# A change to a kernel

A Trainium2 kernel in raw Bass. Each change is traced through the code before it is run; then its result is given, and at the end why.

## The inputs

From the reference program:

~~~python
D_MODEL = 1024
BATCH = 1
SEQ = 256
DEPTH = 2
N_MIXERS = 2
N_RWKV_LAYERS = (DEPTH + N_MIXERS - 1) // N_MIXERS
N_DIFF_LAYERS = DEPTH // N_MIXERS
NORM_EPS = 1e-6
RW_HEAD = 64
RW_HEADS = D_MODEL // RW_HEAD
RW_WIDTH = RW_HEADS * RW_HEAD
RW_N_PROJ = 4
RW_N_MIX = 6
DECAY_LORA = max(32, int(round(1.8 * D_MODEL ** 0.5 / 32)) * 32)
ICLR_LORA = max(32, int(round(1.8 * D_MODEL ** 0.5 / 32)) * 32)
GN_EPS = 64e-5
DA_HEADS = 8
DA_QK_DIM = D_MODEL // DA_HEADS // 2
DA_V_DIM = 2 * DA_QK_DIM
DA_WIDTH = DA_HEADS * DA_V_DIM
DA_SUBLN_EPS = 1e-5
ROPE_THETA = 10000.0
Q_BLOCK = 128
PLE_DIM = 256
N_A_LAYERS = DEPTH // 2
N_B_LAYERS = DEPTH - N_A_LAYERS
D_FF = 2816
FFN_HALF = 0.5
SSM_EXPAND = 2
SSM_D_INNER = SSM_EXPAND * D_MODEL
SSM_HEAD_DIM = 64
SSM_HEADS = SSM_D_INNER // SSM_HEAD_DIM
SSM_GROUPS = 4
SSM_STATE = 128
SSM_CONV = 4
SSM_CHUNK = 256
SSM_CONV_DIM = SSM_D_INNER + 2 * SSM_GROUPS * SSM_STATE
SSM_IN_DIM = SSM_D_INNER + SSM_CONV_DIM + SSM_HEADS
def setup_inputs(seed=0):
    out = dict(first_inputs(seed))
    for name, value in second_inputs(seed + 1).items():
        if name != "x":
            out[name + "_2"] = value
    return out
def setup_inputs(seed=0):
    import zlib
    import numpy as np
    out = dict(_drawn_inputs(seed))
    spreads = {}
    factors = {'rw_w1': 8.0,
     'rw_w2': 8.0,
     'rw_k_k': 2.859,
     'rw_ln_b': 4.516,
     'da_lq1': 5.737,
     'da_lk1': 8.0,
     'da_lq2': 4.596,
     'da_lk2': 7.792,
     'pe_norm': 3.29,
     'ssm_conv_b_2': 5.06,
     'kv_norm_2': 5.269,
     'k_norm_2': 8.0,
     'attn_norm_2': 8.0,
     'q_norm_2': 8.0,
     'sinks_2': 36.324}
    for name, (base, spread) in spreads.items():
        noise = np.random.default_rng([zlib.crc32(name.encode()), seed]).standard_normal(out[name].shape)
        drawn = base * np.exp(spread * noise) if base else spread * noise
        out[name] = __import__('jax').numpy.asarray(drawn.astype(out[name].dtype))
    for name, factor in factors.items():
        out[name] = (out[name] * factor).astype(out[name].dtype)
    return out
~~~

## The kernel

This version passes the check below. Parts that the changes do not touch are left out, as marked.

~~~python
from contextlib import ExitStack
import math
import numpy as np
import concourse.bass as bass
from concourse import mybir
F32 = mybir.dt.float32
F32R = mybir.dt.float32r
ALU = mybir.AluOpType
ACT = mybir.ActivationFunctionType
X = mybir.AxisListType.X
P = 128
T = 256
TT = T // P
D = 1024
# ... lines 15 to 17 left out
COLS = 512
# ... lines 19 to 22 left out
DECAY = math.exp(-0.5)
NEG = -1.0e30
LAMBDA_INIT = 0.8 - 0.6 * math.exp(-0.3)
# ... lines 26 to 31 stand in the diff
CONST_COLS = [
    ("ident", P),
# ... lines 34 to 36 left out
    ("level0_t", P),
# ... lines 38 to 44 stand in the diff
CONST_AT, N_CONST = {}, 0
# ... lines 46 to 48 left out
def constants():
# ... lines 50 to 59 left out
    sign = np.concatenate([-np.ones(half), np.ones(half)])[None, :]
    def tiles(x):
        return x.reshape(TT, P, 64).transpose(1, 0, 2).reshape(P, TT * 64)
    parts = {
        "ident": a == b, "flip": a + b == P - 1, "strict_incl": np.concatenate([a < b, a <= b], 1),
# ... lines 65 to 71 stand in the diff
    return np.ascontiguousarray(np.concatenate([parts[n].astype(f) for n, _ in CONST_COLS], 1))
def bias_picks():
    f = np.float32
    dist = np.arange(BIAS_N) - 127
    n = np.maximum(dist, 0)
# ... lines 77 to 83 left out
class Order:
    def __init__(self, eng, sem):
        self.eng, self.sem, self.n = eng, sem, 0
        self.last = None
    def step(self, ins):
        ins.then_inc(self.sem, 1)
# ... lines 90 to 96 stand in the diff
        self.slabs = []
        self.gemms = {}
# ... lines 99 to 106 left out
        self.gemms[name] = (first, len(self.slabs), COLS)
        for j in range(2):
            self.job(name, j)
    def gemm(self, name, w, k_tiles, c0, cols):
        first = len(self.slabs)
        for k0 in range(0, k_tiles, SLAB_K):
            kn = min(SLAB_K, k_tiles - k0)
            last = k0 + kn == k_tiles
# ... lines 115 to 118 left out
        self.gemms[name] = (first, len(self.slabs), cols)
# ... lines 120 to 171 left out
        elif s in ("ple0", "ple1"):
# ... lines 173 to 264 left out
ROW_SOURCES = {
    "rw": ["rw_norm", "rw_k_k", "rw_k_a", "rw_r_k", "rw_ln_w", "rw_ln_b"],
    "ple0": ["pe_norm0"], "ple1": ["pe_norm1"], "da": ["da_norm"], "final": ["final_norm"],
    "ffn0": ["ffn_norm0"], "ffn1": ["ffn_norm1"], "ffn2": ["ffn_norm2"], "ffn3": ["ffn_norm3"],
    "ssm": ["ssm_norm", "gate_norm0", "gate_norm1"], "kv": ["kv_norm"], "swa": ["attn_norm"],
}
def program(nc, A, out):
# ... lines 272 to 289 left out
    jobs, slabs, gemms = plan.jobs, plan.slabs, plan.gemms
    rows = [(s, r) for s in STAGES for r in ROW_SOURCES[s]]
    row_at = {key: n for n, key in enumerate(rows)}
    with ExitStack() as ctx:
        def sb(name, shape, dt=F32, scope=ctx):
            return scope.enter_context(nc.sbuf_tensor(name, shape, dt))
# ... lines 296 to 298 left out
        h = sb("h", [P, TT, D])
        xn = sb("xn", [P, TT, D])
        raw = sb("raw", [P, RAW_SLOTS, SLAB_K, COLS])
        w_hi = sb("w_hi", [P, PART_SLOTS, SLAB_K, COLS], F32R)
        w_lo = sb("w_lo", [P, PART_SLOTS, SLAB_K, COLS], F32R)
# ... lines 304 to 309 stand in the diff
        kv_k = sb("kv_k", [P, 2, T])
# ... lines 311 to 313 left out
        core = ExitStack()
# ... lines 315 to 320 left out
        rw = ExitStack()
        x_hi.append(sb("x_hi1", [P, KD, T], F32R, rw))
        x_lo.append(sb("x_lo1", [P, KD, T], F32R, rw))
        rw_r = sb("rw_r", [P, TT, D], scope=rw)
        rw_k = sb("rw_k", [P, TT, D], scope=rw)
        rw_v = sb("rw_v", [P, TT, D], scope=rw)
        rw_gate = sb("rw_gate", [P, TT, D], scope=rw)
# ... lines 328 to 335 stand in the diff
        hstat = sb("hstat", [P, 3, TT, 16], scope=rw)
        mu = sb("mu", [P, 6, KD], scope=rw)
        xn_ch = rw_gate[:, :, :].rearrange("p t (k c) -> p (t k) c", c=T)
# ... lines 339 to 344 stand in the diff
        rw.close()
# ... lines 346 to 350 left out
        g_tok = sb("g_tok", [P, 2, TT, COLS], scope=ff)
        silu = sb("silu", [P, TT, COLS], scope=ff)
        bias = sb("bias", [P, 16, T], scope=ff)
# ... lines 354 to 368 left out
        k_tmp = sb("k_tmp", [P, TT, 2, 2, 64], scope=sw)
        v_tmp = sb("v_tmp", [P, TT, P], scope=sw)
# ... lines 371 to 392 left out
        da = ExitStack()
        q_tok = sb("q_tok", [P, TT, D], scope=da)
        k_tok = sb("k_tok", [P, TT, D], scope=da)
        v_tok = sb("v_tok", [P, TT, D], scope=da)
        gate = sb("gate", [P, TT, D], scope=da)
# ... lines 398 to 404 stand in the diff
        sm = sb("sm", [P, 8 * TT, 8], scope=da)
        lq = sb("lq", [P, 4, 64], scope=da)
        lam = sb("lam", [P, 6], scope=da)
        subln = sb("subln", [P, P], scope=da)
        da_stat = sb("da_stat", [P, 2, 16], scope=da)
# ... lines 410 to 416 left out
        ld_const, ld_mu, ld_lora, ld_p = sem("ld_const"), sem("ld_mu"), sem("ld_lora"), sem("ld_p")
# ... lines 418 to 427 left out
        vec_step, act_step, pool_step = sem("vec_step"), sem("act_step"), sem("pool_step")
        stored = sem("stored")
        named = {}
        def event(*name):
            key = "_".join(map(str, name))
            if key not in named:
                named[key] = sem(key)
            return named[key]
        def ready(eng, *name):
            eng.wait_ge(psum_ready, jobs[name] + 1)
        def consumed(eng, *name):
            j = jobs[name]
            eng.wait_ge(bank_free[j % BANKS], j // BANKS + 1)
        def B(*name):
            return bank[jobs[name] % BANKS]
        def frees(ins, *name):
            ins.then_inc(bank_free[jobs[name] % BANKS], 1)
        def slab_released(eng, n):
            kind, what = slabs[n][5]
            if kind == "job":
                eng.wait_ge(psum_ready, jobs[what] + 1)
            else:
                eng.wait_ge(slab_used, what)
        def C(name, part=slice(0, P)):
            lo_, hi_ = CONST_AT[name]
            return const[part, lo_:hi_]
        ident = C("ident")
        stage_before = dict(zip(STAGES[1:], STAGES))
        def h_done(eng, s):
            if s is None:
                eng.wait_ge(ld_const, 32)
            elif s == "rw":
                consumed(eng, (s, "o", 1), TT - 1)
            elif s in ("ple0", "ple1"):
                eng.wait_ge(event(s, "added"), 2 * TT)
# ... lines 463 to 469 stand in the diff
                consumed(eng, s, "turn", 3)
        turned_no = {}
        for name in jobs:
            if name[1] in ("turn", "turn_p", "gt") and name[0] != "rw":
# ... lines 474 to 476 left out
        def _(sp):
# ... lines 478 to 488 left out
            def load_slabs(lo_, hi_):
                for n in range(lo_, hi_):
                    w, k0, kn, c0, cols, _ = slabs[n]
# ... lines 492 to 496 left out
            def load_extras(s):
                if s == "ssm":
                    h_done(sp, stage_before.get(s))
                    sp.dma_start(conv_w[:, :, :], A["ssm_conv_w_2"]).then_inc(ld_ssm, 16)
                    sp.dma_start(conv_b[:, :], A["ssm_conv_b_2"]).then_inc(ld_ssm, 16)
                    for i, n in enumerate(("ssm_dt_bias_2", "ssm_a_log_2", "ssm_d_2")):
                        sp.dma_start(per_head_in[:, i, :], A[n][0].partition_broadcast(P)).then_inc(ld_ssm, 16)
                if s == "kv":
                    h_done(sp, stage_before.get(s))
                    sp.dma_start(rel[0:32, :], A["rel_bias_2"]).then_inc(ld_kv, 16)
                    sp.dma_start(picks[:, :], A["bias_picks"]).then_inc(ld_kv, 16)
                    sp.dma_start(k_norm[:, :], A["k_norm_2"].partition_broadcast(P)).then_inc(ld_kv, 16)
                if s == "swa":
                    h_done(sp, stage_before.get(s))
                    sp.dma_start(sinks[:, :], A["sinks_2"][0].partition_broadcast(P)).then_inc(ld_swa, 16)
                    sp.dma_start(q_norm[:, :], A["q_norm_2"][0].partition_broadcast(P)).then_inc(ld_swa, 16)
                if s == "da":
                    h_done(sp, stage_before.get(s))
                    for i, n in enumerate(("da_lq1", "da_lk1", "da_lq2", "da_lk2")):
                        sp.dma_start(lq[:, i, :], A[n][0].partition_broadcast(P)).then_inc(ld_da, 16)
                    sp.dma_start(subln[:, :], A["da_subln"][0].partition_broadcast(P)).then_inc(ld_da, 16)
                if s == "rw":
                    sp.dma_start(mu[:, :, :], A["rw_mu"]).then_inc(ld_mu, 16)
                    for i, (w1, w2, w0) in enumerate((("rw_w1", "rw_w2", "rw_w0"), ("rw_a1", "rw_a2", "rw_a0"))):
                        sp.dma_start(lora_w1[:, i], A[w1][0].rearrange("(k p) c -> p k c", p=P)).then_inc(ld_lora, 16)
                        sp.dma_start(rw_kap[0:64, i, :], A[w2][0]).then_inc(ld_lora, 16)
                        sp.dma_start(rw_kap[64:65, i, :], A[w0]).then_inc(ld_lora, 16)
            sp.dma_start(p_tok[:, :, :, :], A["p"][:, 0].rearrange("i (t p) c -> p i t c", p=P)).then_inc(ld_p, 16)
            for s in STAGES:
# ... lines 526 to 536 stand in the diff
            sp.dma_start(out[0].rearrange("(t p) d -> p t d", p=P), h[:, :, :]).then_inc(stored, 16)
            sp.wait_ge(stored, 16)
        @block.gpsimd
        def _(pool):
            O = Order(pool, pool_step)
            def power(s, what, dst, src, n):
                pool.wait_ge(event(s, what + "_mean"), 1)
                pool.tensor_tensor(dst, src, minus_half[:, 0:n], ALU.pow).then_inc(event(s, what + "_rstd"), 1)
# ... lines 545 to 551 stand in the diff
                    power(s, "group", hstat[:, 1, :, :].rearrange("p t h -> p (t h)"),
                          hstat[:, 2, :, :].rearrange("p t h -> p (t h)"), 32)
                if s == "da":
                    power(s, "head", da_stat[:, 1, :], da_stat[:, 0, :], 16)
# ... lines 556 to 567 left out
        def _(act):
            O = Order(act, act_step)
            split = [0]
            def hi_parts(name, count=99):
                while split[0] < min(gemms[name][1], gemms[name][0] + count):
                    n = split[0]
                    _, _, kn, _, cols, _ = slabs[n]
                    act.wait_ge(slab_loaded[n % RAW_SLOTS], 16 * (n // RAW_SLOTS + 1))
                    if n >= PART_SLOTS:
                        slab_released(act, n - PART_SLOTS)
                    act.activation(w_hi[:, n % PART_SLOTS, 0:kn, 0:cols], raw[:, n % RAW_SLOTS, 0:kn, 0:cols],
                                   ACT.Copy).then_inc(slab_hi, 1)
# ... lines 580 to 588 stand in the diff
                hi = {"turn": x_hi[0], "turn_p": p_hi, "gt": g_hi}[name[1]]
# ... lines 590 to 596 left out
                    take_hi(tag or s, "turn", i)
# ... lines 598 to 604 stand in the diff
                    ready(act, s, "turn", i)
                    frees(act.activation(xn_ch[:, 2 * i:2 * i + 2, :],
# ... lines 607 to 632 left out
                for b in range(2):
                    for w in range(TT):
# ... lines 635 to 639 left out
                        act.activation(e[0], B(s, "cum", b, w)[:, :], ACT.Exp).then_inc(event(s, "exp_p"), 1)
# ... lines 641 to 645 left out
                for w in range(TT):
                    for gg in range(2):
# ... lines 648 to 660 left out
                        for g in pair:
# ... lines 662 to 664 left out
                            if w == 0:
# ... lines 666 to 669 left out
                                for pp in range(2):
                                    for par in range(2):
                                        r_, c_ = slice(64 * par, 64 * par + 64), pp * P + 64 * par
                                        ins = act.activation(state[r_, 2 * g + pp, 64 * par:64 * par + 64],
                                                             o[r_, c_:c_ + 64], ACT.Copy,
                                                             scale=carry[r_, 2 * g + pp:2 * g + pp + 1])
                                frees(ins, s, "s", w, g)
                hi_parts((s, "o", 0))
# ... lines 678 to 709 stand in the diff
                        frees(act.activation(dst_ch, B(s, "qk", i)[:, :].rearrange("p (k t) -> p k t", k=2),
# ... lines 711 to 720 left out
                    for hd in range(8):
                        for qt in range(TT):
                            u, n = hd * TT + qt, (qt + 1) * P
                            act.wait_ge(event(s, "max"), u + 1)
# ... lines 725 to 733 stand in the diff
                    for b in range(2):
                        hi_parts((s, "out", b))
                        if b == 0:
                            activations(s, "dao")
                elif s == "ssm":
# ... lines 739 to 746 left out
                    act.activation(dts[:, 3], dts[:, 2], ACT.Ln, bias=1.0).then_inc(event(s, "dt_log"), 1)
# ... lines 748 to 751 left out
                    def conv_out(i, j):
# ... lines 753 to 755 left out
                        for c in range(2):
                            tile_ = 4 * i + 2 * j + c
                            dst = bc[:, tile_ - 16, :] if i >= 4 else conv_sum[:, n % 2, c, :]
                            act.activation(dst, conv_sum[:, n % 2, c, :], ACT.Silu,
                                           bias=conv_b[:, tile_:tile_ + 1]).then_inc(event(s, "conv_out"), 1)
# ... lines 761 to 794 left out
                    hi_parts((s, "out", 0), 2)
                    activations(s, "ssmo", 8)
                    for b in range(2):
                        hi_parts((s, "out", b))
# ... lines 799 to 804 stand in the diff
                                         ACT.Copy), s, "vt")
                    ready(act, s, "kt")
                    frees(act.activation(kv_k[:, :, :], B(s, "kt")[:, :].rearrange("p (h t) -> p h t", h=2),
                                         ACT.Copy), s, "kt")
# ... lines 809 to 814 stand in the diff
                        evacuate((s, "q", b), lambda t: sq_tok[:, t, b * COLS:(b + 1) * COLS])
                    for i in range(4):
                        ready(act, s, "qt", i)
                        frees(act.activation(sq_ch[:, 2 * i:2 * i + 2, :],
# ... lines 819 to 830 left out
                    for pr in range(8):
                        for qt in range(TT):
# ... lines 833 to 836 left out
                            for c in range(2):
                                act.activation(s_pr[:, pr % 2, qt, c, 0:n], s_sc[:, u % 2, c, 0:n], ACT.Exp,
                                               bias=s_sm[:, u, 2 + c:3 + c],
                                               accum_out=s_sm[:, u, 4 + c:5 + c]).then_inc(event(s, "exp"), 1)
                            act.activation(s_sm[:, u, 0:2], s_sm[:, u, 0:2], ACT.Exp).then_inc(event(s, "exp"), 1)
# ... lines 842 to 844 left out
                    hi_parts((s, "out", 0))
# ... lines 846 to 852 stand in the diff
                            take_hi(s, "gt", b, i)
                    for b, (_, cols) in enumerate(blocks):
                        hi_parts((s, "u", b))
                        hi_parts((s, "v", b))
# ... lines 857 to 866 left out
        def _(dve):
            O = Order(dve, vec_step)
            split = [0]
            def lo_parts(name, count=99):
                while split[0] < min(gemms[name][1], gemms[name][0] + count):
                    n = split[0]
                    _, _, kn, _, cols, _ = slabs[n]
                    dve.wait_ge(slab_hi, n + 1)
                    hi = w_hi[:, n % PART_SLOTS, 0:kn, 0:cols]
                    dve.tensor_tensor(w_lo[:, n % PART_SLOTS, 0:kn, 0:cols], raw[:, n % RAW_SLOTS, 0:kn, 0:cols],
                                      hi.bitcast(F32), ALU.subtract).then_inc(slab_lo, 1)
                    split[0] += 1
            def use_row(s, r):
                n = row_at[(s, r)]
                dve.wait_ge(row_loaded[n % ROW_SLOTS], 16 * (n // ROW_SLOTS + 1))
                return row[:, n % ROW_SLOTS, :]
            def release_row():
                O.settle()
                dve.sem_inc(row_used, 1)
            def signal(ins, sem_, value):
                ins.then_inc(sem_, 1)
                O.last = (sem_, value)
# ... lines 889 to 905 stand in the diff
# ... lines 906 to 915 left out
            def add_to_h(name, c0, scale=1.0):
                cols = gemms[name][2]
                for t in range(TT):
                    ready(dve, name, t)
                    dst = h[:, t, c0:c0 + cols]
                    frees_bank(dve.scalar_tensor_tensor(out=dst, in0=B(name, t)[:, 0:cols], scalar=scale, in1=dst,
                                                        op0=ALU.mult, op1=ALU.add), name, t)
# ... lines 923 to 929 stand in the diff
# ... lines 930 to 934 left out
                def mix(dst, m, sem_, value):
                    for k in range(KD):
                        ins = dve.scalar_tensor_tensor(out=dst[:, k, :], in0=dx_ch[:, k, :], scalar=mu[:, m, k:k + 1],
# ... lines 938 to 940 left out
                    signal(ins, sem_, value)
# ... lines 942 to 1050 left out
                mean, rstd, var = (hstat[:, i, :, :] for i in range(3))
# ... lines 1052 to 1071 left out
                O.step(dve.tensor_tensor(xn[:, :, :], xn[:, :, :], rw_r[:, :, :], ALU.add))
                O.settle()
                signal(dve.tensor_tensor(xn[:, :, :], xn[:, :, :], rw_gate[:, :, :], ALU.mult), event(s, "gated"), 1)
                activations(s, "rwo")
# ... lines 1076 to 1090 stand in the diff
                        for t in range(TT):
                            c = slice(b * COLS, (b + 1) * COLS)
                            consumed(dve, (s, "g", b), t)
                            O.step(dve.tensor_tensor(sig[:, t, c], sig[:, t, c], p_out[:, t, c], ALU.mult))
# ... lines 1095 to 1106 stand in the diff
                    O.settle()
                    signal(dve.tensor_reduce(lam[:, 0:2], lq[:, 0:4:2, :], X, ALU.add), event(s, "lq_dots"), 1)
                    O.step(dve.tensor_scalar(subln[:, :], subln[:, :], 1.0 - LAMBDA_INIT, None, ALU.mult))
                    dve.wait_ge(event(s, "lq_exp"), 1)
# ... lines 1111 to 1113 left out
                    for i, x in enumerate((q_tok, k_tok)):
                        for b in range(2):
                            consumed(dve, (s, 2 * i + b), TT - 1)
                        for t in range(TT):
# ... lines 1118 to 1124 left out
                            O.step(dve.tensor_tensor(xv, xv, cos, ALU.mult))
# ... lines 1126 to 1146 stand in the diff
                        O.settle()
                        O.step(dve.tensor_scalar(expo[:, u % 2, 1, 0:n], expo[:, u % 2, 1, 0:n], sm[:, u, 7:8],
# ... lines 1149 to 1171 left out
                    signal(dve.tensor_tensor(xv, xv, da_stat[:, 1, :].unsqueeze(2).broadcast_to([P, 16, P]),
                                             ALU.mult), event(s, "heads"), 1)
                    lo_parts((s, "out", 0))
                    activations(s, "dao")
# ... lines 1176 to 1183 stand in the diff
                    raw_, nabs, ex, lg, one_, dt, dta, nacum = (dts[:, i] for i in range(8))
# ... lines 1185 to 1219 left out
                    for n, i in enumerate(CONV_ORDER):
                        if n < 5:
                            lo_parts((s, "xb", CONV_ORDER[n + 1]), 1)
                        for j in range(2):
# ... lines 1224 to 1230 left out
                            for k in range(4):
                                if k:
                                    O.settle()
                                for c in range(2):
# ... lines 1235 to 1239 left out
                                    else:
                                        ins = dve.scalar_tensor_tensor(out=dst, in0=src, scalar=w_, in1=dst,
# ... lines 1242 to 1260 left out
                    for u in range(SSM_H // 2 + 1):
                        if u < SSM_H // 2:
# ... lines 1263 to 1276 left out
                            dve.sem_inc(event(s, "seg"), 1)
# ... lines 1278 to 1304 left out
                    for b in range(2):
                        gain = use_row(s, "gate_norm%d" % b)
# ... lines 1307 to 1315 left out
                        release_row()
                    activations(s, "ssmo", 8)
                    for b in range(2):
# ... lines 1319 to 1338 stand in the diff
                                                 ALU.mult))
                    O.settle()
                    O.step(dve.tensor_reduce(sw_stat[:, 0, 0:4], k_sq[:, :, :, :].rearrange("p t h c -> p (t h) c"),
                                             X, ALU.add))
# ... lines 1343 to 1352 left out
                    signal(dve.tensor_copy(k_tmp[:, :, :, 1, :].rearrange("p t h c -> p (t h) c"),
# ... lines 1354 to 1362 stand in the diff
                    dve.wait_ge(ld_swa, 32)
                    def sw_heads(x):
                        return x[:, :, :].rearrange("p t (h c) -> p (t h) c", c=64)
                    O.step(dve.tensor_tensor(xn[:, :, :], sq_tok[:, :, :], sq_tok[:, :, :], ALU.mult))
# ... lines 1367 to 1378 left out
                    for u in range(8 * TT):
                        pr, qt = u // TT, u % TT
                        n = (qt + 1) * P
                        if u >= 2:
                            dve.wait_ge(event(s, "exp"), 3 * (u - 1))
# ... lines 1384 to 1396 left out
                        dve.wait_ge(event(s, "exp"), 3 * (u + 1))
# ... lines 1398 to 1401 left out
                        for c in range(2):
                            v = s_pr[:, pr % 2, qt, c, 0:n]
                            signal(dve.tensor_scalar(v, v, s_sm[:, u, 6 + c:7 + c], None, ALU.mult),
                                   event(s, "att"), 2 * u + c + 1)
                    lo_parts((s, "out", 0))
                    activations(s, "swao")
# ... lines 1408 to 1416 stand in the diff
                            ready(dve, s, "gt", b - 2, blocks[b - 2][1] // 256 - 1)
                        for t in range(TT):
# ... lines 1419 to 1426 stand in the diff
                    for b in range(len(blocks)):
                        lo_parts((s, "u", b))
# ... lines 1429 to 1433 left out
                    lo_parts((s, "d", 0), 2)
                    gated(len(blocks) - 1)
                    gated_lo(len(blocks) - 1)
                    for b in range(2):
# ... lines 1438 to 1443 stand in the diff
            def begin(*name):
# ... lines 1445 to 1449 left out
            def end(ins):
                ins.then_inc(psum_ready, 1)
            def gemm(name, hi, lo_, need=None):
                first, last, cols = gemms[name]
# ... lines 1454 to 1473 left out
            def gemm_by_channel(name, hi, lo_, need):
                first, last, _ = gemms[name]
# ... lines 1476 to 1479 left out
                for j in range(2):
                    o = begin(name, j)
                    for c in range(2):
                        dst = o[:, c * T:(c + 1) * T]
                        cols = slice((2 * j + c) * P, (2 * j + c + 1) * P)
# ... lines 1485 to 1491 left out
            def turn(name, src, k0, nk=2):
                o = begin(*name)
                for k in range(nk):
                    for t in range(TT):
                        c = (k0 + k) * P
# ... lines 1497 to 1507 stand in the diff
                    for i in range(k0 // 2, (k0 + kn + 1) // 2):
# ... lines 1509 to 1647 left out
            for s in STAGES:
# ... lines 1649 to 1660 left out
                elif s == "da":
# ... lines 1662 to 1668 left out
                    def weigh_values(hd):
# ... lines 1670 to 1680 left out
                        end(pe.matmul(o[:, P:2 * P], a[:, 2, :], v[1], start=False, stop=True))
                    for hd in range(8):
                        for qt in range(TT):
# ... lines 1684 to 1691 stand in the diff
                    turn_activations(s, "dao", lambda: pe.wait_ge(event(s, "heads"), 1))
                    for b in range(2):
                        gemm((s, "out", b), x_hi[0], x_lo[0], turned("dao"))
                elif s == "ssm":
# ... lines 1696 to 1866 left out
~~~

## The check

Each version is built for the chip and then run in the instruction-level simulator with its race detector on. The run must end, and the outputs must be finite and agree with the reference within bounds. A version can fail by a data race, a semaphore race, a deadlock, NaN or inf, wrong values, a read of memory that it has not written, or a refusal by the build. The simulator fills memory that was never written with NaN and refuses most reads of bytes that still belong to an earlier tile. The race detector takes semaphore waits and drains, with what follows from them, as order. Queue order serves between TensorE's matmuls and transposes, except in the row-tile case below; on another engine it does not order a compute instruction's write after an earlier compute instruction's read, whatever the distance. It also counts as data races, when nothing orders them, two engines on one PSUM bank and 32-partition quadrant, reads included; two matmuls from different row tiles of one tiling mode into one bank and quadrant; and two Pool instructions in which different Q7 cores both read or both write the same 16 partitions, the cores being counted from each operand's start partition. A wait on an engine's compute instruction covers its earlier compute instructions. Most reads of SBUF or PSUM bytes last written under another tensor's name are refused, padding included.

## Change 1, to the kernel above

~~~diff
--- before.py
+++ after.py
@@ -26,6 +26,7 @@
 SSM_H = 32
 CONV_ORDER = (4, 5, 0, 1, 2, 3)
 BIAS_N = 3 * P
+DEFERRED = ("ple0", "ple1", "da", "ffn0", "ffn1", "ffn2", "ffn3", "kv", "swa")
 STAGES = ["rw", "ple0", "da", "ple1", "final", "ffn0", "ssm", "ffn1", "kv", "ffn2", "swa", "ffn3"]
 def column_blocks(n):
     return [(c, min(COLS, n - c)) for c in range(0, n, COLS)]
@@ -38,7 +39,7 @@
     ("cum", P),
     ("cumx", P),
     ("ends", 2),
-    ("causal", 2 * P),
+    ("causal", P),
     ("cos", TT * 64), ("sin", TT * 64),
     ("tri", 2 * P),
 ]
@@ -65,7 +66,7 @@
         "levels": np.concatenate(levels, 1), "level0_t": levels[0].T,
         "cum": -DECAY * ((a <= b) * 1.0 - (a < 64)), "cumx": -DECAY * ((a < b) * 1.0 - (a < 64)),
         "ends": np.concatenate([-DECAY * (a >= 64), -DECAY * (a < 64)], 1),
-        "causal": np.concatenate([np.zeros((P, P)), np.where(b > a, NEG, 0.0)], 1),
+        "causal": np.where(b > a, NEG, 0.0),
         "cos": tiles(np.cos(ang)), "sin": tiles(np.sin(ang) * sign),
         "tri": np.concatenate([a <= b, np.ones((P, P))], 1),
     }
@@ -90,7 +91,8 @@
         self.n += 1
         self.last = (self.sem, self.n)
     def settle(self):
-        self.eng.wait_ge(*self.last)
+        if self.last:
+            self.eng.wait_ge(*self.last)
 class Plan:
     def __init__(self):
         self.jobs = {}
@@ -304,6 +306,7 @@
         row = sb("row", [P, ROW_SLOTS, D])
         const = sb("const", [P, N_CONST])
         stat = sb("stat", [P, 8])
+        junk = sb("junk", [P, COLS], mybir.dt.bfloat16)
         first_half = ExitStack()
         p_tok = sb("p_tok", [P, TT, TT, 256], scope=first_half)
         first_half.close()
@@ -328,8 +331,7 @@
         rw_sig = sb("rw_sig", [P, TT, D], scope=rw)
         rw_a = sb("rw_a", [P, TT, D], scope=rw)
         rw_kap = sb("rw_kap", [P, TT, D], scope=rw)
-        rhs_sb = sb("rhs_sb", [P, 2, 2, P], scope=rw)
-        un_sb = sb("un_sb", [P, 2, 2, P], scope=rw)
+        level_a = sb("level_a", [P, 2, 4, P], scope=rw)
         state = sb("state", [P, 8, P], scope=rw)
         carry = sb("carry", [P, 8], scope=rw)
         bonus = sb("bonus", [P, TT, 16], scope=rw)
@@ -339,6 +341,8 @@
         dx_ch = xn[:, :, :].rearrange("p t (k c) -> p (t k) c", c=T)
         mix_v = rw_v[:, :, :].rearrange("p t (k c) -> p (t k) c", c=T)
         mix_k = rw_k[:, :, :].rearrange("p t (k c) -> p (t k) c", c=T)
+        rhs_sb = rw_sig[:, 1, 0:COLS].rearrange("p (g i c) -> p g i c", g=2, i=2)
+        un_sb = rw_sig[:, 1, COLS:D].rearrange("p (g i c) -> p g i c", g=2, i=2)
         x_mask = rw_sig[:, 0, :].rearrange("p (g i c) -> p g i c", g=2, i=4)
         lora_w1 = rw_r[:, 0, :].rearrange("p (x k c) -> p x k c", x=2, k=KD)
         lora_t = rw_r[:, 1, 0:2 * T].rearrange("p (x t) -> p x t", x=2)
@@ -398,7 +402,6 @@
         rot = sb("rot", [P, TT, D], scope=da)
         q_ch = sb("q_ch", [P, KD, T], scope=da)
         k_ch = sb("k_ch", [P, KD, T], scope=da)
-        scores = sb("scores", [P, 2, 2, T], scope=da)
         expo = sb("expo", [P, 2, 2, T], scope=da)
         att = sb("att", [P, 2, TT, T], scope=da)
         att_ch = sb("att_ch", [P, 2, 3, P], scope=da)
@@ -463,7 +466,7 @@
             elif s in ("da", "swa", "ssm"):
                 consumed(eng, (s, "out", 1), TT - 1)
             elif s == "final":
-                eng.wait_ge(event(s, "scaled"), TT)
+                eng.wait_ge(event(s, "normed"), TT)
             elif s.startswith("ffn"):
                 consumed(eng, (s, "d", 1), TT - 1)
             elif s == "kv":
@@ -526,11 +529,14 @@
                 here = [n for n, (st, _) in enumerate(rows) if st == s]
                 mine = [g for g in gemms if g[0] == s]
                 load_rows(here[0] + min(len(here), ROW_SLOTS))
-                load_extras(s)
+                if s == "rw":
+                    load_extras(s)
                 for g in mine:
                     if g == mine[max(0, len(mine) - 2)]:
                         load_rows(here[-1] + 1)
                     load_slabs(gemms[g][0], gemms[g][1])
+                    if g == mine[0] and s != "rw":
+                        load_extras(s)
                 if not mine:
                     load_rows(here[-1] + 1)
             h_done(sp, STAGES[-1])
@@ -545,7 +551,7 @@
             O.step(pool.memset(minus_half[:, :], -0.5))
             O.settle()
             for s in STAGES:
-                power(s, "norm", stat[:, 4:6], stat[:, 2:4], 2)
+                power(s, "norm", stat[:, 6:8], stat[:, 4:6], 2)
                 if s == "rw":
                     power(s, "kap", hstat[:, 1, :, :].rearrange("p t h -> p (t h)"),
                           hstat[:, 0, :, :].rearrange("p t h -> p (t h)"), 32)
@@ -580,9 +586,22 @@
                     split[0] += 1
             def squares(s):
                 h_done(act, stage_before.get(s))
-                for t in range(TT):
-                    act.activation(xn[:, t, :], h[:, t, :], ACT.Square, accum_out=stat[:, t:t + 1]) \
-                        .then_inc(event(s, "squares"), 1)
+                for b in range(2):
+                    for t in range(TT):
+                        O.step(act.activation(junk[:, :], h[:, t, b * COLS:(b + 1) * COLS], ACT.Square,
+                                              accum_out=stat[:, 2 * b + t:2 * b + t + 1]))
+                        if (b, t) == (1, 1):
+                            O.settle()
+                            act.sem_inc(event(s, "squares"), 1)
+                        O.settle()
+            def rstd(s, t):
+                if s not in DEFERRED:
+                    return 1.0
+                if s not in waited_for:
+                    act.wait_ge(event(s, "norm_rstd"), 1)
+                    waited_for.add(s)
+                return stat[:, 6 + t:7 + t]
+            waited_for = set()
             def take_hi(*name):
                 ready(act, *name)
                 i = name[-1]
@@ -598,7 +617,8 @@
             def evacuate(name, dst, func=ACT.Copy):
                 for t in range(TT):
                     ready(act, name, t)
-                    frees(act.activation(dst(t), B(name, t)[:, 0:gemms[name][2]], func), name, t)
+                    scale = 1.0 if name[1] == "p" else rstd(name[0], t)
+                    frees(act.activation(dst(t), B(name, t)[:, 0:gemms[name][2]], func, scale=scale), name, t)
             def rwkv(s):
                 hi_parts((s, "r", 0))
                 for i in range(4):
@@ -678,32 +698,37 @@
                 activations(s, "rwo")
                 hi_parts((s, "o", 1))
             for s in STAGES:
-                squares(s)
+                if s not in DEFERRED:
+                    squares(s)
                 if s == "rw":
                     rwkv(s)
                 elif s in ("ple0", "ple1"):
                     hi_parts((s, "p", 0))
                     take_hi(s, "turn_p", 0)
                     hi_parts((s, "p", 1))
+                    hi_parts((s, "g", 0), 1)
                     for b in range(2):
                         evacuate((s, "p", b), lambda t: p_out[:, t, b * COLS:(b + 1) * COLS])
                     activations(s)
+                    squares(s)
                     for b in range(2):
                         hi_parts((s, "g", b))
                         if b:
                             evacuate((s, "g", 0), lambda t: sig[:, t, 0:COLS], ACT.Sigmoid)
                     evacuate((s, "g", 1), lambda t: sig[:, t, COLS:D], ACT.Sigmoid)
                 elif s == "da":
+                    hi_parts((s, 0))
                     activations(s)
+                    squares(s)
                     dst = [q_tok, q_tok, k_tok, k_tok, v_tok, v_tok, gate, gate]
-                    hi_parts((s, 0))
                     for i in range(8):
                         if i < 7:
                             hi_parts((s, i + 1))
+                        if i == 4:
+                            act.wait_ge(event(s, "lq_dots"), 1)
+                            act.activation(lam[:, 2:4], lam[:, 0:2], ACT.Exp).then_inc(event(s, "lq_exp"), 1)
                         evacuate((s, i), lambda t: dst[i][:, t, (i % 2) * COLS:(i % 2 + 1) * COLS],
                                  ACT.Silu if i >= 6 else ACT.Copy)
-                    act.wait_ge(event(s, "lq_dots"), 1)
-                    act.activation(lam[:, 2:4], lam[:, 0:2], ACT.Exp).then_inc(event(s, "lq_exp"), 1)
                     for i in range(8):
                         ready(act, s, "qk", i)
                         dst_ch = (q_ch if i < 4 else k_ch)[:, 2 * (i % 4):2 * (i % 4) + 2, :]
@@ -725,9 +750,9 @@
                             if u >= 2:
                                 act.wait_ge(event(s, "att"), u - 1)
                             for c in range(2):
-                                act.activation(expo[:, u % 2, c, 0:n], scores[:, u % 2, c, 0:n], ACT.Exp,
-                                               bias=sm[:, u, 2 + c:3 + c], scale=64 ** -0.5,
-                                               accum_out=sm[:, u, 4 + c:5 + c]).then_inc(event(s, "exp"), 1)
+                                frees(act.activation(expo[:, u % 2, c, 0:n], B(s, "s", hd, qt, c)[:, 0:n], ACT.Exp,
+                                                     bias=sm[:, u, 2 + c:3 + c], scale=64 ** -0.5,
+                                                     accum_out=sm[:, u, 4 + c:5 + c]), s, "s", hd, qt, c)
                         if hd:
                             weigh_values(hd - 1)
                     weigh_values(7)
@@ -799,6 +824,7 @@
                 elif s == "kv":
                     hi_parts((s, "kv"))
                     activations(s)
+                    squares(s)
                     ready(act, (s, "kv"), TT - 1)
                     ready(act, s, "vt")
                     frees(act.activation(kv_v[:, :, :], B(s, "vt")[:, 0:2 * P].rearrange("p (t c) -> p t c", t=TT),
@@ -809,6 +835,7 @@
                 elif s == "swa":
                     hi_parts((s, "q", 0))
                     activations(s)
+                    squares(s)
                     for b in range(2):
                         if b == 0:
                             hi_parts((s, "q", 1))
@@ -846,7 +873,9 @@
                     activations(s, "swao")
                     hi_parts((s, "out", 1))
                 elif s.startswith("ffn"):
+                    hi_parts((s, "u", 0))
                     activations(s)
+                    squares(s)
                     blocks = ffn_blocks()
                     def gated_hi(b):
                         for i in range(blocks[b][1] // 256):
@@ -889,17 +918,41 @@
             def frees_bank(ins, *name):
                 frees(ins, *name)
                 O.last = (bank_free[jobs[name] % BANKS], jobs[name] // BANKS + 1)
-            def norm(s, dst=None):
-                dve.wait_ge(event(s, "squares"), TT)
-                signal(dve.tensor_scalar(stat[:, 2:4], stat[:, 0:2], 1.0 / D, 1e-6, ALU.mult, ALU.add),
+            def mean_square(s):
+                dve.wait_ge(event(s, "squares"), 1)
+                O.step(dve.tensor_tensor(stat[:, 4:6], stat[:, 0:2], stat[:, 2:4], ALU.add))
+                O.settle()
+                signal(dve.tensor_scalar(stat[:, 4:6], stat[:, 4:6], 1.0 / D, 1e-6, ALU.mult, ALU.add),
                        event(s, "norm_mean"), 1)
+            def norm(s, dst, done):
+                mean_square(s)
                 gain = use_row(s, ROW_SOURCES[s][0])
                 dve.wait_ge(event(s, "norm_rstd"), 1)
                 for t in range(TT):
-                    signal(dve.scalar_tensor_tensor(out=(dst or xn)[:, t, :], in0=h[:, t, :],
-                                                    scalar=stat[:, 4 + t:5 + t], in1=gain, op0=ALU.mult,
-                                                    op1=ALU.mult), event(s, "scaled"), t + 1)
+                    signal(dve.scalar_tensor_tensor(out=dst[:, t, :], in0=h[:, t, :],
+                                                    scalar=stat[:, 6 + t:7 + t], in1=gain, op0=ALU.mult,
+                                                    op1=ALU.mult), event(s, done), t + 1)
                 release_row()
+            def rstd(s, t):
+                if s not in waited_for:
+                    dve.wait_ge(event(s, "norm_rstd"), 1)
+                    waited_for.add(s)
+                return stat[:, 6 + t:7 + t]
+            waited_for = set()
+            def gain_next(s, b):
+                after = STAGES[STAGES.index(s) + 1] if s in STAGES[:-1] else STAGES[0] if s is None else None
+                if after not in DEFERRED:
+                    return
+                gain = use_row(after, ROW_SOURCES[after][0])
+                O.settle()
+                c = slice(b * COLS, (b + 1) * COLS)
+                for t in range(TT):
+                    signal(dve.tensor_tensor(xn[:, t, c], h[:, t, c], gain[:, c], ALU.mult),
+                           event(after, "scaled"), 2 * b + t + 1)
+                if b:
+                    release_row()
+                elif s not in (None, "final", "kv") and not s.startswith("ple"):
+                    lo_parts(next(g for g in gemms if g[0] == after), 1)
             def take_lo(*name):
                 dve.wait_ge(turned_hi, turned_no[name])
                 i = name[-1]
@@ -923,7 +976,7 @@
             def over(x, n):
                 return x.unsqueeze(1).broadcast_to([P, n, x.shape[1]])
             def rwkv(s):
-                norm(s)
+                norm(s, xn, "scaled")
                 O.step(dve.memset(lora_t[64:65, :, :], 1.0))
                 signal(dve.memset(state[:, :, :], 0.0), event(s, "state_zeroed"), 1)
                 for i in range(4):
@@ -1076,15 +1129,19 @@
                 lo_parts((s, "o", 1))
                 for b in range(2):
                     add_to_h((s, "o", b), b * COLS)
+                    gain_next(s, b)
+            h_done(dve, None)
+            for b in range(2):
+                gain_next(None, b)
             for s in STAGES:
                 if s == "rw":
                     rwkv(s)
                 elif s in ("ple0", "ple1"):
                     lo_parts((s, "p", 0))
                     take_lo(s, "turn_p", 0)
-                    norm(s)
                     lo_parts((s, "p", 1))
                     activations(s)
+                    mean_square(s)
                     lo_parts((s, "g", 0))
                     for b in range(2):
                         lo_parts((s, "g", b))
@@ -1095,12 +1152,16 @@
                             O.settle()
                             signal(dve.tensor_tensor(h[:, t, c], h[:, t, c], sig[:, t, c], ALU.add),
                                    event(s, "added"), b * TT + t + 1)
+                        gain_next(s, b)
                 elif s == "final":
-                    norm(s, h)
+                    norm(s, h, "normed")
+                    for b in range(2):
+                        gain_next(s, b)
                 elif s == "da":
-                    norm(s)
+                    lo_parts((s, 0))
                     activations(s)
-                    for i in range(8):
+                    mean_square(s)
+                    for i in range(5):
                         lo_parts((s, i))
                     dve.wait_ge(ld_da, 16 * 5)
                     O.step(dve.tensor_tensor(lq[:, 0:4:2, :], lq[:, 0:4:2, :], lq[:, 1:4:2, :], ALU.mult))
@@ -1126,21 +1187,19 @@
                             O.settle()
                             signal(dve.tensor_tensor(x[:, t, :], x[:, t, :], rot[:, t, :], ALU.add),
                                    event(s, "roped"), 2 * i + t + 1)
+                        lo_parts((s, 5 + i))
+                    lo_parts((s, 7))
                     for u in range(8 * TT):
                         hd, qt = u // TT, u % TT
                         n = (qt + 1) * P
-                        if u >= 2:
-                            dve.wait_ge(event(s, "exp"), 2 * (u - 1))
                         for c in range(2):
                             ready(dve, s, "s", hd, qt, c)
-                            frees_bank(dve.tensor_tensor(scores[:, u % 2, c, 0:n], B(s, "s", hd, qt, c)[:, 0:n],
-                                                         C("causal")[:, T - n:T], ALU.add), s, "s", hd, qt, c)
-                        O.settle()
-                        O.step(dve.tensor_reduce(sm[:, u, 0:2], scores[:, u % 2, :, 0:n], X, ALU.max))
+                            O.step(dve.tensor_reduce(sm[:, u, c:c + 1], B(s, "s", hd, qt, c)[:, 0:n], X, ALU.max))
                         O.settle()
                         signal(dve.tensor_scalar(sm[:, u, 2:4], sm[:, u, 0:2], -(64 ** -0.5), None, ALU.mult),
                                event(s, "max"), u + 1)
-                        dve.wait_ge(event(s, "exp"), 2 * (u + 1))
+                        for c in range(2):
+                            consumed(dve, s, "s", hd, qt, c)
                         O.step(dve.reciprocal(sm[:, u, 6:8], sm[:, u, 4:6]))
                         O.settle()
                         O.step(dve.tensor_scalar(sm[:, u, 7:8], sm[:, u, 7:8], lam[:, 5:6], None, ALU.mult))
@@ -1176,8 +1235,9 @@
                     lo_parts((s, "out", 1))
                     for b in range(2):
                         add_to_h((s, "out", b), b * COLS)
+                        gain_next(s, b)
                 elif s == "ssm":
-                    norm(s)
+                    norm(s, xn, "scaled")
                     lo_parts((s, "dt"))
                     activations(s)
                     signal(dve.memset(conv_in[:, :, :, 0:3], 0.0), event(s, "padded"), 1)
@@ -1319,20 +1379,25 @@
                         lo_parts((s, "out", b))
                     for b in range(2):
                         add_to_h((s, "out", b), b * COLS)
+                        gain_next(s, b)
                 elif s == "kv":
                     h_done(dve, stage_before.get(s))
                     signal(dve.memset(rel[32:33, :], 1.0), event(s, "rel_one"), 1)
-                    norm(s)
                     ready(dve, s, "bias")
                     frees_bank(dve.tensor_copy(bias_rows[:, :], B(s, "bias")[0:16, 0:BIAS_N]), s, "bias")
                     lo_parts((s, "kv"))
                     activations(s)
+                    mean_square(s)
+                    for b in range(2):
+                        gain_next(s, b)
                     dve.wait_ge(ld_kv, 16 * 3)
                     for t in range(TT):
                         ready(dve, (s, "kv"), t)
-                        O.step(dve.tensor_copy(k_tmp[:, t, :, 0, :],
-                                               B((s, "kv"), t)[:, 0:P].rearrange("p (h c) -> p h c", c=64)))
-                        frees_bank(dve.tensor_copy(v_tmp[:, t, :], B((s, "kv"), t)[:, P:2 * P]), (s, "kv"), t)
+                        O.step(dve.tensor_scalar(k_tmp[:, t, :, 0, :],
+                                                 B((s, "kv"), t)[:, 0:P].rearrange("p (h c) -> p h c", c=64),
+                                                 rstd(s, t), None, ALU.mult))
+                        frees_bank(dve.tensor_scalar(v_tmp[:, t, :], B((s, "kv"), t)[:, P:2 * P], rstd(s, t),
+                                                     None, ALU.mult), (s, "kv"), t)
                     O.settle()
                     for t in range(TT):
                         O.step(dve.tensor_tensor(k_sq[:, t, :, :], k_tmp[:, t, :, 0, :], k_tmp[:, t, :, 0, :],
@@ -1354,9 +1419,9 @@
                                            k_tmp[:, :, :, 0, :].rearrange("p t h c -> p (t h) c")),
                            event(s, "keys"), 1)
                 elif s == "swa":
-                    norm(s)
                     lo_parts((s, "q", 0))
                     activations(s)
+                    mean_square(s)
                     lo_parts((s, "q", 1))
                     for b in range(2):
                         consumed(dve, (s, "q", b), TT - 1)
@@ -1408,9 +1473,11 @@
                     lo_parts((s, "out", 1))
                     for b in range(2):
                         add_to_h((s, "out", b), b * COLS)
+                        gain_next(s, b)
                 elif s.startswith("ffn"):
-                    norm(s)
+                    lo_parts((s, "u", 0))
                     activations(s)
+                    mean_square(s)
                     blocks = ffn_blocks()
                     def gated(b):
                         if b >= 2:
@@ -1419,8 +1486,10 @@
                             consumed(dve, (s, "u", b), t)
                             ready(dve, (s, "v", b), t)
                             cols = blocks[b][1]
-                            frees_bank(dve.tensor_tensor(g_tok[:, b % 2, t, 0:cols], silu[:, t, 0:cols],
-                                                         B((s, "v", b), t)[:, 0:cols], ALU.mult), (s, "v", b), t)
+                            frees_bank(dve.scalar_tensor_tensor(
+                                out=g_tok[:, b % 2, t, 0:cols], in0=B((s, "v", b), t)[:, 0:cols],
+                                scalar=rstd(s, t), in1=silu[:, t, 0:cols], op0=ALU.mult, op1=ALU.mult),
+                                (s, "v", b), t)
                     def gated_lo(b):
                         for i in range(blocks[b][1] // 256):
                             take_lo(s, "gt", b, i)
@@ -1438,6 +1507,7 @@
                         lo_parts((s, "d", b))
                     for b in range(2):
                         add_to_h((s, "d", b), b * COLS, 0.5)
+                        gain_next(s, b)
         @block.tensor
         def _(pe):
             nth = [0]
@@ -1497,11 +1567,11 @@
                         mm = pe.transpose(o[:, (k * TT + t) * P:(k * TT + t + 1) * P], src[:, t, c:c + P], ident)
                 end(mm)
             def turn_activations(s, tag=None, wait=None):
-                if wait is None:
-                    pe.wait_ge(event(s, "scaled"), TT)
-                else:
+                if wait:
                     wait()
                 for i in range(4):
+                    if wait is None and i % 2 == 0:
+                        pe.wait_ge(event(s, "scaled"), 2 * (i // 2 + 1) if s in DEFERRED else TT)
                     turn((tag or s, "turn", i), xn, 2 * i)
             def turned(tag):
                 def need(k0, kn):
@@ -1684,8 +1754,9 @@
                             for c in range(2):
                                 o = begin(s, "s", hd, qt, c)
                                 rows_ = slice(64 * c, 64 * c + 64)
-                                end(pe.matmul(o[:, 0:(qt + 1) * P], q_ch[rows_, hd, qt * P:(qt + 1) * P],
-                                              k_ch[rows_, hd, 0:(qt + 1) * P], start=True, stop=True))
+                                pe.matmul(o[:, 0:(qt + 1) * P], q_ch[rows_, hd, qt * P:(qt + 1) * P],
+                                          k_ch[rows_, hd, 0:(qt + 1) * P], start=True, stop=False)
+                                end(pe.matmul(o[:, qt * P:(qt + 1) * P], ident, C("causal"), start=False, stop=True))
                         if hd:
                             weigh_values(hd - 1)
                     weigh_values(7)
~~~

### Trace

1. The hunks, in order.
- `DEFERRED` lists nine stages. "causal" shrinks from 256 to 128 columns. `Order.settle` skips when nothing was stepped.
- New `junk` [128,512] bf16; `rhs_sb` and `un_sb` become views of `rw_sig[:,1,:]`; `level_a` is allocated; `scores` goes.
- `h_done("final")` uses "normed". SP moves `load_extras` behind the first gemm's slabs. Pool reads `stat[4:6]` and writes `stat[6:8]`.
- ACT: `squares` in halves and later; `evacuate` scales by rstd; the lambda Exp moves to i==4; da's Exp reads PSUM and frees the bank.
- DVE: `mean_square`, `gain_next`, `rstd`; kv and ffn scale on evacuation; da's max reads PSUM.
- PE: turns wait in halves; scores gain a mask matmul.

2. Space and views. `rhs_sb` and `un_sb` were 2·2·128·4 = 2048 bytes each; `level_a` is 2·4·128·4 = 4096, so rw is level. No printed line uses `level_a`. Shared growth is 1024 (`junk`) minus 512 (`const`); da loses 4096. The growth is small and the total cannot be formed.
Do the views in `rw_sig[:,1,:]` overwrite live decay values? `x_mask` already sits in `rw_sig[:,0,:]`. The printed ACT loop finishes all `B(s, "cum", b, w)` for both b and w before the `for w`/`for gg` recurrence. The first write of `rhs_sb` is left out, so nothing printed shows an overlap; this stays a residual risk.

3. stat columns. `2 * b + t` gives 0,1,2,3. `mean_square` adds 0:2 and 2:4 into 4:6, settles, and signals "norm_mean". Pool writes 6:8, within eight columns. The `sem_inc` of "squares" follows `O.settle()`, so all four sums have landed, and the DVE waits for 1. `junk` is only a bf16 sink; the accumulator column is F32.

4. Can the next stage's squares overwrite `stat[0:4]` too early? Usually `h_done(prev)` waits on a DVE instruction after `mean_square(prev)`. For kv it waits only for turn 3, which now precedes `mean_square("kv")`. But ACT then does `ready(act, s, "vt")`; vt turns `v_tmp`, which the DVE writes after `rstd(s, t)` waited on "norm_rstd". That chain puts the kv mean before ACT reaches ffn2's squares.
For `stat[6:8]`, Pool waits for "norm_mean" of the next stage, which follows ACT's settled squares and the DVE's own queue, covering earlier scale reads. For `stat[4:6]` in stages where only ACT waited on rstd, the order goes Pool, ACT wait, ACT squares, DVE wait. Closed.

5. xn and `gain_next`. After `add_to_h((s,"out",0))` the DVE writes `xn[:, t, 0:512]`, while gemm ("out",1) may still run. That gemm reads `x_hi`/`x_lo` (in ssm `y_hi`/`y_lo`), not xn; its turns were issued before it, and `ready` on an out job covers them. The next stage's turns sit behind gemm ("out",1) in PE order, and `take_hi` waits on the turn, so `x_hi` is not overwritten early; the Trainium skill's TensorE page states that MATMULs start and complete in program order.
"scaled" counts `2*b+t+1`: 1,2,3,4. Turns 0 and 1 need 2, turns 2 and 3 need 4: columns 0–511 and 512–1023. In kv, `activations(s)` precedes `gain_next`, so kv's turns have read xn. Each half opens with `O.settle()` on the last h write; `release_row` settles the h reads before a later `add_to_h`.

6. Rows. The use order becomes rw's six, ple0, da, ple1, final, ffn0, ssm's three, ffn1, kv, ffn2, swa, ffn3: still `STAGES` order. `gain_next` returns for None (rw), ple1 (final), ffn0 (ssm) and ffn3 (None).

7. Deadlock from early `lo_parts(..., 1)`? DVE waits for the next stage's first slab from ACT. ACT opens ple, da, kv, swa and ffn with `hi_parts` of that gemm, before any `h_done`. SP loads those slabs before `load_extras`, whose `h_done` would otherwise close a cycle. If ACT needs a slot freed by gemm ("out",1), its lo parts were already made, so PE finishes without the DVE.
In kv, the DVE does `ready(dve, s, "bias")` before the full `lo_parts`, while the `rel` load now follows kv's slabs. With the first slab already split, two slabs fit any ring; more slabs depend on `RAW_SLOTS` and `SLAB_K`, which are left out.

8. da's projection order. DVE splits 0–4, signals "lq_dots", waits for "lq_exp". ACT at i=4 does `hi_parts((s, 5))`, then Exp. Gemm 5 needs raw slots, and gemm 4 is already split, so the ring must hold one gemm (count left out). At i=5 `hi_parts((s, 6))` may wait for lo of 5, which follows q's rotation; that needs evacuations 0 and 1, long done. k needs 2 and 3, also done. Then 6 and 7 follow. No cycle appears.

9. da scores. `pe.transpose`-style identity: `ident.T @ causal` adds −1e30 where key b exceeds query a, into columns `qt*P:(qt+1)*P`. For qt=0 that is 0:128, for qt=1 128:256. The first matmul has `start=True` over all n columns, so the second accumulates.
Is it a row-tile conflict? The first has K=64 at row 0 or 64, the second K=128: different tiling modes. The refusal concerns two row tiles of one mode, and the full tile overlaps both halves of the array, so queue order should serve. This is the least certain access.
DVE reads both banks, settles, signals "max"; ACT reads after it and frees. DVE's `consumed` for both c precedes `reciprocal` and the expo scaling. `expo[:, u % 2]` is still guarded by "att". The removed "exp" waits guarded `scores`, which is gone, and accumulators now covered by `consumed`. Banks are never read by two engines at once.

10. Values. rstd is per token, which is the partition of every gemm output in the deferred stages, so scaling after the product equals scaling before. "p" is excluded by `name[1] == "p"`. Sigmoid, Silu and Copy take the scale before the function. In ffn, v is scaled on the DVE with one PSUM input and SBUF `silu`: legal. The u evacuation is left out; if it goes through `evacuate`, it is scaled. kv scales k and v before the squares of k.

11. ACT in ple now writes `p_hi` and `p_out` before `h_done(prev)`. Could that overwrite memory still being read by rw or da? Those writes wait on PE jobs issued behind the out gemm, which depends on "gated"/"heads" and their lo parts; the DVE's remaining work reads PSUM, h, the row and weight slabs. That closes it.

12. Weighing. No certain fault appears. Remaining doubts are the hidden lifetime of `rw_sig[:,1,:]`, the ring sizes in steps 7 and 8, and the mask matmul across K=64 and K=128. The riskiest new access is ACT's Exp straight from the score bank, closed by the "max" wait and by `consumed` on the DVE. The forecast is a pass.

Verdict before the run: it passes the check (chance of passing: 75 in 100).

### Result

The version passed the check.

## Why change 1 passed

A near version failed with a data race:

~~~text
RaceCondition: Single-core race (core 0)
WRITE(stat) without proper synchronization with prior op WRITE(stat) which is DVE instruction #1, but this WRITE is only synchronized with DVE instructions through #0.
Prior Instruction I-2506 : DVE Memset wait:S[ld_const]>=32 out=[dt.float32@stat_set:[[8, 128], [1, 8]]] mode=Const constant=0  update:S[vec_step]++1
Current Instruction I-636 : ACT Activation wait:S[ld_const]>=32 out=[dt.bfloat16@junk_set:[[512, 128], [1, 512]], dt.float32@stat_set:[[8, 128], [1, 1]]] in=[dt.float32@h_set:[[2048, 128], [1, 512]], 0, 1, 0] func=ActivationFunctionType.Square  update:S[act_step]++1
~~~

From that version to this one:

~~~diff
--- before.py
+++ after.py
@@ -92,5 +92,6 @@
         self.last = (self.sem, self.n)
     def settle(self):
-        self.eng.wait_ge(*self.last)
+        if self.last:
+            self.eng.wait_ge(*self.last)
 class Plan:
     def __init__(self):
@@ -1131,5 +1132,4 @@
                     gain_next(s, b)
             h_done(dve, None)
-            O.step(dve.memset(stat[:, :], 0.0))
             for b in range(2):
                 gain_next(None, b)
~~~

The easiest place to break is the first touch of `stat`. In stage rw, `squares` begins after only `h_done(act, None)`, that is `ld_const` at 32, and writes columns 0 to 3 through `accum_out`. `dve.wait_ge(event(s, "squares"), 1)` keeps the DVE away until all four sums have settled. It then writes 4:6, and Pool writes 6:8 after "norm_mean". Each column is written before it is read, so no initial clear is needed.

The near version added `O.step(dve.memset(stat[:, :], 0.0))` after `h_done(dve, None)`. Its message names this pair: I-2506, the DVE Memset over eight columns, and I-636, the ACT Square writing one column. Both show `wait:S[ld_const]>=32`. A wait that both share does not order one behind the other, and ACT waits on nothing the memset increments. That rule comes from the check and the message. This version has no such memset, so ACT is the first printed writer of columns 0 to 3.

The guard in `settle` is not what cures the race. `gain_next(None, b)` returns before its settle because rw is not in `DEFERRED`, and the first settle in `mean_square` follows an `O.step`.

On a chip a late memset could clear sums already written; not run.

The trace in hindsight. The forecast was right. Step 3 decided it: the four accumulator columns, the settled "squares" increment and the split 0:4, 4:6, 6:8 match the code. The trace listed the guard in `settle` but never tested whether an unset `last` is reached. Left-out lines or a guess carried the lifetime of `rw_sig[:,1,:]` in step 2, the ring sizes in steps 7 and 8, the mask matmul's row tiles in step 9, the u evacuation in step 10 and the PE job order in step 11. The pass settles these doubts for the simulator; it settles none for the chip.

To carry over. When a change adds or drops an initial clear of a small statistics buffer shared by engines, check that a wait orders the first writer on each other engine behind the clear; a load semaphore that both wait on orders neither behind the other.
